# A change to a kernel

A Trainium2 kernel in raw Bass. Each change is traced through the code before it is run; then its result is given, and at the end why.

## The inputs

From the reference program:

~~~python
D_MODEL = 1024
BATCH = 1
SEQ = 1024
DEPTH = 2
GRID_W = 64
CTX_LEN = 256
N_HEADS = 8
QK_NOPE_DIM = 64
QK_ROPE_DIM = 32
QK_HEAD_DIM = QK_NOPE_DIM + QK_ROPE_DIM
V_HEAD_DIM = 64
Q_LORA_RANK = 256
KV_LORA_RANK = 128
MLA_WIDTH = N_HEADS * V_HEAD_DIM
ROPE_AXIS_DIM = QK_ROPE_DIM // 2
ROPE_BASE = 10000.0
Q_BLOCK = 128
FOURIER_GROUPS = 4
FOURIER_GROUP_DIM = 128
FOURIER_WIDTH = FOURIER_GROUPS * FOURIER_GROUP_DIM
MIX_WIDTH = MLA_WIDTH + FOURIER_WIDTH
IN_PROJ_WIDTH = Q_LORA_RANK + KV_LORA_RANK + QK_ROPE_DIM + FOURIER_WIDTH
N_EXPERTS = 16
N_EXPERT_GROUPS = 4
EXPERTS_PER_GROUP = N_EXPERTS // N_EXPERT_GROUPS
TOP_K = 2
D_EXPERT = 256
EXPERT_BLOCK = 128
EPS = 1e-6
kernel_name = "hymba_mla_fnet_grouped_moe_dit"
_drawn_inputs = setup_inputs
def setup_inputs(seed: int = 0) -> dict:
    key = jax.random.key(seed)
    ks = jax.random.split(key, 24)
    D, L, E = D_MODEL, DEPTH, N_EXPERTS
    nrm = lambda k, shape, fan_in: jax.random.normal(k, shape, jnp.float32) * fan_in ** -0.5
    gain = lambda k, shape: 1.0 + 0.02 * jax.random.normal(k, shape, jnp.float32)
    return {
        "x": jax.random.normal(ks[0], (BATCH, SEQ, D), jnp.float32),
        "c": jax.random.normal(ks[1], (BATCH, D), jnp.float32),
        "ctx": jax.random.normal(ks[2], (BATCH, CTX_LEN, D), jnp.float32),
        "c_ctx": jax.random.normal(ks[3], (D,), jnp.float32),
        "w_ada": nrm(ks[4], (L, D, 6 * D), D) * 0.5,
        "b_ada": 0.01 * jax.random.normal(ks[5], (L, 6 * D), jnp.float32),
        "norm_mix": gain(ks[6], (L, D)),
        "norm_ffn": gain(ks[7], (L, D)),
        "w_in": nrm(ks[8], (L, D, IN_PROJ_WIDTH), D),
        "q_a_norm": gain(ks[9], (L, Q_LORA_RANK)),
        "w_q_b": nrm(ks[10], (L, Q_LORA_RANK, N_HEADS * QK_HEAD_DIM), Q_LORA_RANK),
        "kv_a_norm": gain(ks[11], (L, KV_LORA_RANK)),
        "w_kv_b": nrm(ks[12], (L, KV_LORA_RANK, N_HEADS * (QK_NOPE_DIM + V_HEAD_DIM)), KV_LORA_RANK),
        "q_norm": gain(ks[13], (L, QK_HEAD_DIM)),
        "k_norm": gain(ks[14], (L, QK_HEAD_DIM)),
        "w_fourier": nrm(ks[15], (L, FOURIER_GROUPS, FOURIER_GROUP_DIM, FOURIER_GROUP_DIM), FOURIER_GROUP_DIM),
        "w_out": nrm(ks[16], (L, MIX_WIDTH, D), MIX_WIDTH),
        "router_w": nrm(ks[17], (D, E), D),
        "router_bias": 0.01 * jax.random.normal(ks[18], (E,), jnp.float32),
        "w_gate": nrm(ks[19], (L, E, D, D_EXPERT), D),
        "w_up": nrm(ks[20], (L, E, D, D_EXPERT), D),
        "w_down": nrm(ks[21], (L, E, D_EXPERT, D), D_EXPERT),
    }
def setup_inputs(seed=0):
    import zlib
    import numpy as np
    out = dict(_drawn_inputs(seed))
    spreads = {}
    factors = {'ctx': 3.375,
     'norm_mix': 3.587,
     'q_a_norm': 8.0,
     'kv_a_norm': 4.187,
     'q_norm': 8.0,
     'k_norm': 8.0}
    for name, (base, spread) in spreads.items():
        noise = np.random.default_rng([zlib.crc32(name.encode()), seed]).standard_normal(out[name].shape)
        drawn = base * np.exp(spread * noise) if base else spread * noise
        out[name] = __import__('jax').numpy.asarray(drawn.astype(out[name].dtype))
    for name, factor in factors.items():
        out[name] = (out[name] * factor).astype(out[name].dtype)
    return out
~~~

## The kernel

This version passes the check below. Parts that the changes do not touch are left out, as marked.

~~~python
from contextlib import ExitStack
import numpy as np
import concourse.bass as bass
from concourse import mybir
P = 128
D = 1024
KD = D // P
SEQ, CTX = 1024, 256
LAT_TILES, CTX_TILES = SEQ // P, CTX // P
TILES = CTX_TILES + LAT_TILES
TOK = TILES * P
DEPTH = 2
# ... lines 13 to 16 left out
FG, FD = 4, 128
# ... lines 18 to 37 left out
def constant_tile():
# ... lines 39 to 42 left out
    put("ident", np.eye(P))
# ... lines 44 to 75 left out
def build_backbone(nc, x, c, ctx, c_ctx, w_ada, b_ada, norm_mix, norm_ffn, w_in, q_a_norm, w_q_b,
                   kv_a_norm, w_kv_b, q_norm, k_norm, w_fourier, w_out, router_w, router_bias,
                   w_gate, w_up, w_down, cst, tid, out):
    es = ExitStack()
    with es:
        def sb(name, shape, dt=F32):
            return es.enter_context(nc.sbuf_tensor(name, shape, dt))
        def sem(name):
            return es.enter_context(nc.semaphore(name))
        def dram(name, shape, dt=F32):
            return nc.dram_tensor(name, shape, dt, kind="Internal").ap()
        rows_d = dram("rows_d", (DEPTH, 2, 6 * D))
        qT_d = dram("qT_d", (TILES, QK, HEADS * P))
        xmid_d = dram("xmid_d", (TOK, D))
        xnext_d = dram("xnext_d", (TOK, D))
        f_d = dram("f_d", (TOK, D))
        NBMAX = 2 * TOK // P + NE
        ids_d = dram("ids_d", (NBMAX * P, 1), I32)
        yb_d = dram("yb_d", (NBMAX * P, D))
# ... lines 95 to 98 left out
        ident = k("ident")
        KV = sb("KV", [P, 15360])
        ZO = sb("ZO", [P, TILES * FW])
        R1 = sb("R1", [P, 13312])
        R2 = sb("R2", [P, 11776])
        TID = sb("TID", [P, TILES], I32)
        PR = sb("PR", [67, DEPTH, P])
        PCOL = sb("PCOL", [P, DEPTH, 67])
        CR = sb("CR", [KD, 2, P])
        CE = sb("CE", [KD, 2, P])
        SC = sb("SC", [P, KD, 2])
        MOD = sb("MOD", [P, DEPTH, 2, 48])
        ROWS = sb("ROWS", [96, P])
        GN = sb("GN", [P, DEPTH, 2, QK])
        WF = sb("WF", [P, FG * FD])
        FM = sb("FM", [P, 2, FG * FD])
        RW = sb("RW", [P, KD, NE])
# ... lines 116 to 119 left out
        FB = sb("FB", [1, NE], I32)
        BE = sb("BE", [1, NBMAX], I32)
        DST = sb("DST", [P, 2, TILES], I32)
        WT = sb("WT", [P, 2, TILES])
        IDS = sb("IDS", [P, NBMAX], I32)
        IDX = sb("IDX", [P, 4], I32)
        PS = es.enter_context(nc.psum_tensor("PS", [P, 8, 512], F32))
        def bank(b, lo=0, hi=512):
# ... lines 128 to 134 stand in the diff
        wqb = R1[:, 7424:8960].rearrange("p (k n) -> p k n", k=2)
        wkv = R1[:, 8960:9984]
        UV = R1[:, 0:8192].rearrange("p (z g n) -> p z g n", z=2, g=FG)
        FT = R1[:, 8192:13312].rearrange("p (g n) -> p g n", g=FG)
        wout = R1[:, 0:8192].rearrange("p (k n) -> p k n", k=KD)
        def take(sizes):
            o, views = 0, []
            for s in sizes:
                views.append(R2[:, o:o + s])
                o += s
            assert o <= 11776, o
# ... lines 146 to 152 stand in the diff
        dst_ = sem("dve_step")
        ast_ = sem("act_step")
        pst_ = sem("pool_step")
        pool_turns = sem("pool_turns")
        x_in, wb_in = sem("x_in"), sem("wb_in")
        xstd, xrstd, xn_ready, xT_ps, hT_ready = sem("xstd"), sem("xrstd"), sem("xn_ready"), sem("xT_ps"), sem("hT_ready")
        z_ps, c_ps, z_ready, c_ready, cstd = sem("z_ps"), sem("c_ps"), sem("z_ready"), sem("c_ready"), sem("cstd")
        crstd, cn_ready, cTn_ps, cT_ready, qkv_ps = sem("crstd"), sem("cn_ready"), sem("cTn_ps"), sem("cT_ready"), sem("qkv_ps")
        qv_ready, k_ready, kr_ready = sem("qv_ready"), sem("k_ready"), sem("kr_ready")
        wsq, wss, wstd, wg_ready, wr_ready = sem("wsq"), sem("wss"), sem("wstd"), sem("wg_ready"), sem("wr_ready")
        qkT_ps, q_staged, kT_ready, q_stored = sem("qkT_ps"), sem("q_staged"), sem("kT_ready"), sem("q_stored")
        wf_in, fm_ps, fm_ready, y_ready = sem("wf_in"), sem("fm_ps"), sem("fm_ready"), sem("y_ready")
        uv_ps, uv_act, uv_dve, ft_ps, ft_ready = sem("uv_ps"), sem("uv_act"), sem("uv_dve"), sem("ft_ps"), sem("ft_ready")
        qs_in = [sem(f"qs_in{h}") for h in range(HEADS)]
        s_ps, nmax, p_ready, rinv, o_ps, o_ready = (sem("s_ps"), sem("nmax"), sem("p_ready"), sem("rinv"),
                                                    sem("o_ps"), sem("o_ready"))
        pT_ps = [sem(f"pT_ps{i}") for i in range(3)]
        pT_ready = [sem(f"pT_ready{i}") for i in range(3)]
        CS = CTX_TILES * HEADS
        wo_in, rd_in, xd_in = sem("wo_in"), sem("rd_in"), [sem("xd_in0"), sem("xd_in1")]
        o_staged, oT_ps, oT_ready, fx_ready, op_ps = sem("o_staged"), sem("oT_ps"), sem("oT_ready"), sem("fx_ready"), sem("op_ps")
        gx_ready, x1_ready, fstd, f0_ready, f_ready = sem("gx_ready"), sem("x1_ready"), sem("fstd"), sem("f0_ready"), sem("f_ready")
        xm_out, f_out, fT_ps, fTa, fTd, rt_ps = [sem("xm_out0"), sem("xm_out1")], [sem("f_out0"), sem("f_out1")], sem("fT_ps"), sem("fTa"), sem("fTd"), sem("rt_ps")
        rw_in, lexp, M_ready, rk_ps, dest_ready = sem("rw_in"), sem("lexp"), sem("M_ready"), sem("rk_ps"), sem("dest_ready")
        id0_ready, id0_out, ids_out, ids_in, idf_ready, ids_ps, ids_ready = (sem("id0_ready"), sem("id0_out"), sem("ids_out"), sem("ids_in"),
                                                                  sem("idf_ready"), sem("ids_ps"), sem("ids_ready"))
        we_in = [sem("we_in0"), sem("we_in1")]
        idx_ready, xg_in = sem("idx_ready"), [sem("xg_in0"), sem("xg_in1")]
        bT_ps, bTa, bTd, gu_ps, gexp, act_ready, aT_ps, aT_ready, yb_ps, yba, ybd = (
            sem("bT_ps"), sem("bTa"), sem("bTd"), sem("gu_ps"), sem("gexp"), sem("act_ready"), sem("aT_ps"),
            sem("aT_ready"), sem("yb_ps"), sem("yba"), sem("ybd"))
        yb_out = [sem("yb_out0"), sem("yb_out1")]
        g2_in, y_in, xm_in, xo_ready, xo_out = sem("g2_in"), [sem("y_in0"), sem("y_in1")], [sem("xm_in0"), sem("xm_in1")], sem("xo_ready"), [sem("xo_out0"), sem("xo_out1")]
        cmb = sem("cmb")
        block = es.enter_context(nc.Block())
        def ge(eng, s, v):
            if not isinstance(v, int) or v > 0:
                eng.wait_ge(s, v)
# ... lines 191 to 193 left out
            def add(self, ins):
                ins.then_inc(self.s, 1)
                self.n += 1
# ... lines 197 to 201 left out
        def loop(eng, chain, lo, hi, body):
            if chain is None:
                with eng.Fori(lo // 2, hi // 2) as j:
                    body(2 * j, j, 0)
                    body(2 * j + 1, j, 1)
                return
            b0, n0 = chain.base, chain.n
            per = count(chain, body)
            with eng.Fori(lo // 2, hi // 2) as j:
                chain.base = b0 + n0 + (j - lo // 2) * per
                chain.n = 0
                body(2 * j, j, 0)
                body(2 * j + 1, j, 1)
                assert chain.n == per, (chain.n, per)
            chain.base, chain.n = b0, n0 + (hi // 2 - lo // 2) * per
        def count(chain, body):
            return 2 * body.steps
        def mixer_steps(eng, chain, step):
# ... lines 220 to 222 left out
            loop(eng, chain, 2, TILES - 2, step)
# ... lines 224 to 227 left out
        def context_steps(l, attend, ahead):
# ... lines 229 to 233 left out
            ahead(*after[0])
            ahead(*after[1])
# ... lines 236 to 238 left out
        def lat_steps(attend, n, tile, last):
            for h in range(HEADS):
                nxt = None if last and h >= HEADS - 2 else (n + (h >= HEADS - 2), (h + 2) % HEADS, TILES)
                attend(n, h, TILES, tile, nxt)
        (xbuf, xn, hT_, c0, c1, cn, cT_, Wr, Wq, Wg, rt, qst_) = take(
            [D, D, D, CW, CW, 384, 384, 2 * HEADS * QK, 2 * HEADS * QK, 2 * HEADS * QK, 512, HEADS * P])
        csb = [c0, c1]
        hT = hT_.rearrange("p (k n) -> p k n", k=KD)
# ... lines 247 to 255 left out
        xd0, xd1, Ost, mx0, mx1, tg, ff0, ff1, fTb = take([D, D, 512, D, D, D, D, D, D])
        xd, mx = [xd0, xd1], [a.rearrange("p (k n) -> p k n", k=KD) for a in (mx0, mx1)]
        fr = [ff0, ff1]
        fT = fTb.rearrange("p (k n) -> p k n", k=KD)
        xg0, xg1, bt0, bt1, Es, Rs, a0, a1, at0, yo0, yo1 = take([D, D, D, D, DE, DE, DE, DE, DE, D, D])
        xg, bT = [xg0, xg1], [a.rearrange("p (k n) -> p k n", k=KD) for a in (bt0, bt1)]
# ... lines 262 to 264 left out
        G2, ya0, ya1, yb0, yb1, xm0, xm1 = take([2 * D, D, D, D, D, D, D])
# ... lines 266 to 269 left out
        G6v, GSv, GW, NBL, NBI_, PE1, PE2, CB, CB2, IDF, USE, ORD, ORD2 = [R2[:, 2048 + o:2048 + o + n] for o, n in
            ((0, 240), (240, 40), (280, 40), (320, 16), (336, 16), (352, 16), (368, 16), (384, 576), (960, 40), (1000, 128), (1400, 16), (1416, 16), (1432, 16))]
        NBI = NBI_.bitcast(I32)
        IDR = R2[:, 3200:3200 + P].bitcast(I32)
        IDG = R2[:, 3328:3328 + 40]
        def mirrored(n):
            return 3 * (min(n, 20) // 5) + max(0, min(n, 20) % 5 - 2)
        def first_tile(l):
            return 0 if l == 0 else CTX_TILES
        def nblocks(l):
            return 2 * (TILES - first_tile(l)) + NE
        @block.sync
        def _(sp):
            sp.sem_inc(we_in[1], 16)
            sp.sem_inc(q_stored, 16)
            sp.dma_start(CST[:], cst[:, :]).then_inc(cst_in, 16)
            sp.dma_start(CR[:, 0, :], c.rearrange("a (k n) -> (a k) n", k=KD)).then_inc(cin, 16)
            sp.dma_start(CR[:, 1, :], c_ctx.rearrange("(k n) -> k n", k=KD)).then_inc(cin, 16)
            for l in range(DEPTH):
                sp.dma_start(PR[0:48, l, :], b_ada[l].rearrange("(k n) -> k n", n=P)).then_inc(prm_in, 16)
                sp.dma_start(PR[48:56, l, :], norm_mix[l].rearrange("(k n) -> k n", n=P)).then_inc(prm_in, 16)
                sp.dma_start(PR[56:64, l, :], norm_ffn[l].rearrange("(k n) -> k n", n=P)).then_inc(prm_in, 16)
# ... lines 292 to 308 stand in the diff
            sp.dma_start(RW[:], router_w.rearrange("(k p) e -> p k e", p=P)).then_inc(rw_in, 16)
# ... lines 310 to 332 stand in the diff
                def step(t, h, u, cur=True, nxt=True, qkv=True, qt=True, l=l, B=B):
                    if nxt:
                        ge(sp, xn_ready, B + t + 1)
                        if l > 0:
                            src = xnext_d[bass.ds((t + 1) * P, P), :]
                        elif isinstance(t, int) and t + 1 < CTX_TILES:
                            src = ctx[0, (t + 1) * P:(t + 2) * P, :]
                        else:
                            src = x[0, bass.ds((t + 1 - CTX_TILES) * P, P), :]
                        sp.dma_start(xbuf, src).then_inc(x_in, 16)
                    if qt:
                        sp.wait_ge(q_staged, B + t - 1)
                        sp.dma_start(qT_d[bass.ds(t - 2, 1)].rearrange("a d n -> (a d) n"), qst_[0:QK, :]).then_inc(q_stored, 16)
# ... lines 346 to 348 left out
                def qload(n, tile, h):
                    if not isinstance(n, int) or n > QB:
                        sp.wait_ge(s_ps, HEADS * (n - 1) + h + 1)
                    sp.dma_start(QS[0:QK, h, :], qT_d[bass.ds(tile, 1), :, h * P:(h + 1) * P].rearrange("a d n -> (a d) n")
# ... lines 353 to 357 left out
                    for t in range(CTX_TILES):
                        for h in range(HEADS):
                            qload(n0 + t, t, h)
                    n0 += CTX_TILES
                for h in range(HEADS):
                    qload(n0, CTX_TILES, h)
                sp.wait_ge(ft_ps, (12 if l == 0 else 20))
                sp.dma_start(wout, w_out[l].rearrange("(k p) n -> p k n", p=P)).then_inc(wo_in, 16)
# ... lines 366 to 371 stand in the diff
                for s in range(2):
                    sp.dma_start(rowsD[:, s].rearrange("p v n -> p (v n)"),
                                 rows_d[l, s:s + 1, 2 * D:5 * D].to_broadcast([P, 3 * D])).then_inc(rd_in, 16)
                def load_expert(o, u, l=l):
                    e = sp.value_load(EO[0:1, bass.ds(o, 1)], min_val=0, max_val=NE - 1)
                    w = wslot[u]
                    gu = w[:, 0:KD * 2 * DE].rearrange("p (k z n) -> p k z n", k=KD, z=2)
                    for z, src in ((0, w_gate), (1, w_up)):
                        sp.dma_start(gu[:, :, z, :], src[l, bass.ds(e, 1)].rearrange("a (k p) n -> p (a k) n", p=P)
                                     ).then_inc(we_in[u], 16)
                    sp.dma_start(w[:, KD * 2 * DE:].rearrange("p (k n) -> p k n", n=D),
                                 w_down[l, bass.ds(e, 1)].rearrange("a (k p) n -> p (a k) n", p=P)).then_inc(we_in[u], 16)
                DB = 0 if l == 0 else TILES
                def dstep(t, h, u, l=l, DB=DB, t0=t0):
# ... lines 386 to 388 left out
                    if l > 0:
                        src = xnext_d[bass.ds(t * P, P), :]
                    elif isinstance(t, int) and t < CTX_TILES:
                        src = ctx[0, t * P:(t + 1) * P, :]
                    else:
                        src = x[0, bass.ds((t - CTX_TILES) * P, P), :]
                    sp.dma_start(xd[u], src).then_inc(xd_in[u], 16)
                def dstore(t, h, u, DB=DB, t0=t0):
                    d = t + (DB - t0)
                    sp.wait_ge(x1_ready, d + 1)
                    sp.dma_start(xmid_d[bass.ds(t * P, P), :], xd[u]).then_inc(xm_out[u], 16)
                    sp.wait_ge(f_ready, d + 1)
                    sp.dma_start(f_d[bass.ds(t * P, P), :], fr[u]).then_inc(f_out[u], 16)
# ... lines 402 to 409 left out
                loop(sp, None, CTX_TILES, TILES - 2, dboth)
# ... lines 411 to 415 left out
                NB = nblocks(l)
                sp.wait_ge(ids_out, 16 * 2 * dn)
                sp.dma_start(IDR[0:NB, :], ids_d[0:NB * P].rearrange("(b p) a -> b (p a)", p=P)).then_inc(ids_in, 16)
                BB = 0 if l == 0 else nblocks(0)
                load_expert(0, 0)
                load_expert(1, 1)
                def experts(e, h, u, BB=BB):
                    fb = sp.value_load(FB[0:1, bass.ds(e - 1, 1)], min_val=0, max_val=NBMAX)
# ... lines 424 to 429 stand in the diff
                for s in range(2):
                    sp.dma_start(G2[:, s], rows_d[l, s:s + 1, 5 * D:6 * D].to_broadcast([P, D])).then_inc(g2_in, 16)
                def cload(t, h, u, DB=DB, t0=t0):
                    hh = h + (DB - t0) // 2
                    ge(sp, xo_out[u], 16 * hh)
                    sp.dma_start(xm[u], xmid_d[bass.ds(t * P, P), :]).then_inc(xm_in[u], 16)
                def cstore(t, h, u, DB=DB, t0=t0, l=l):
                    sp.wait_ge(xo_ready, t + (DB - t0) + 1)
                    dst = xnext_d[bass.ds(t * P, P), :] if l == 0 else out[0, bass.ds((t - CTX_TILES) * P, P), :]
# ... lines 439 to 444 left out
                loop(sp, None, t0, TILES - 2, cboth)
# ... lines 446 to 452 left out
        def _(pe):
            pe.wait_ge(cst_in, 16)
            pe.wait_ge(prm_in, 16 * 5 * DEPTH)
            pe.wait_ge(csilu, 1)
            for s in range(2):
                mm = pe.transpose(bank(7, 8 * s, 8 * s + 8), CR[:, s, :], ident[0:KD, 0:KD])
            mm.then_inc(cT_ps, 1)
            for l in range(DEPTH):
                mm = pe.transpose(bank(6, P * l, P * l + 67), PR[:, l, :], ident[0:67, 0:67])
# ... lines 462 to 491 stand in the diff
                        ge(pe, z_ready, B + t)
                        for kk in range(KD):
                            mm = pe.matmul(bank(3), hT[:, kk, :], win[:, kk, CW:INW], start=(kk == 0), stop=(kk == KD - 1))
                        mm.then_inc(z_ps, 1)
                        ge(pe, cstd, B + t)
                        for kk in range(KD):
                            mm = pe.matmul(bank(2, 0, CW), hT[:, kk, :], win[:, kk, 0:CW], start=(kk == 0), stop=(kk == KD - 1))
                        mm.then_inc(c_ps, 1)
                    if qt:
                        pe.wait_ge(wr_ready, B + t - 1)
                        for hh in range(2 * HEADS):
                            mm = pe.transpose(PS[0:QK, 4 + hh // 4, (hh % 4) * P:(hh % 4 + 1) * P], W3[2][:, hh, :], ident)
                        mm.then_inc(qkT_ps, 1)
                    if nxt:
                        pe.wait_ge(xn_ready, B + t + 2)
                        for kk in range(KD):
                            mm = pe.transpose(bank(kk // 4, (kk % 4) * P, (kk % 4 + 1) * P), xn[:, kk * P:(kk + 1) * P], ident)
                        mm.then_inc(xT_ps, 1)
                    if qkv:
# ... lines 511 to 514 left out
                        for kk in range(2):
                            pe.matmul(bank(4, 0, 480), cT[:, kk, :], wqb[:, kk, 0:480], start=(kk == 0), stop=(kk == 1))
                        for kk in range(2):
                            pe.matmul(bank(5, 0, 288), cT[:, kk, :], wqb[:, kk, 480:768], start=(kk == 0), stop=(kk == 1))
                        pe.matmul(bank(6), cT[:, 2, :], wkv[:, 0:512], start=True, stop=True)
                        pe.matmul(bank(7), cT[:, 2, :], wkv[:, 512:1024], start=True, stop=True).then_inc(qkv_ps, 1)
                    if cur:
# ... lines 522 to 524 left out
                        for kk in range(3):
                            mm = pe.transpose(bank(5, kk * P, (kk + 1) * P), cn[:, kk * P:(kk + 1) * P], ident)
# ... lines 527 to 534 left out
                for g in range(FG):
# ... lines 536 to 548 left out
                for g in range(FG):
# ... lines 550 to 557 left out
                if l == 0:
                    pe.wait_ge(y_ready, 2)
                    for g in range(FG):
# ... lines 561 to 568 left out
                    for g in range(FG):
# ... lines 570 to 626 left out
                def project(t, u, DB=DB, t0=t0):
# ... lines 628 to 631 left out
                    for half in range(2):
                        for kk in range(KD):
                            mm = pe.matmul(bank(2 * u + half), mx[u][:, kk, :], wout[:, kk, half * 512:(half + 1) * 512],
                                           start=(kk == 0), stop=(kk == KD - 1))
                    mm.then_inc(op_ps, 1)
                def route(t, u, DB=DB, t0=t0):
# ... lines 638 to 641 left out
                    for kk in range(KD):
                        mm = pe.transpose(bank(5 + kk // 4, (kk % 4) * P, (kk % 4 + 1) * P), fr[u][:, kk * P:(kk + 1) * P], ident)
# ... lines 644 to 646 left out
                    for kk in range(KD):
                        mm = pe.matmul(PS[:, 7, bass.ds(t * NE, NE)], fT[:, kk, :], RW[:, kk, :], start=(kk == 0), stop=(kk == KD - 1))
                    mm.then_inc(rt_ps, 1)
                def dstep(t, h, u, first=False, last=False):
                    project(t, u)
                    if not last:
# ... lines 653 to 658 left out
                loop(pe, None, t0 + 2, TILES - 2, dstep)
                dstep(TILES - 2, 0, 0)
                dstep(TILES - 1, 0, 1, last=True)
# ... lines 662 to 666 left out
                NB = nblocks(l)
                pe.wait_ge(idf_ready, l + 1)
                pe.transpose(bank(2, 0, NB), IDF[0:NB, :], ident[0:NB, 0:NB]).then_inc(ids_ps, 1)
                pe.wait_ge(ids_ready, l + 1)
                BB = 0 if l == 0 else nblocks(0)
                def btrans(b, h, u, BB=BB):
# ... lines 673 to 675 left out
                    for kk in range(KD):
                        mm = pe.transpose(bank(kk // 4, (kk % 4) * P, (kk % 4 + 1) * P), xg[u][:, kk * P:(kk + 1) * P], ident)
                    mm.then_inc(bT_ps, 1)
                def gate_up(b, e, u, BB=BB, l=l):
# ... lines 680 to 685 left out
                    for kk in range(KD):
                        mm = pe.matmul(bank(2 + u), bT[u][:, kk, :], KV[:, bass.ds(off + kk * 512, 512)],
                                       start=(kk == 0), stop=(kk == KD - 1))
                    mm.then_inc(gu_ps, 1)
                def down(b, e, u, BB=BB):
                    pe.wait_ge(act_ready, BB + b + 1)
                    ge(pe, aT_ready, BB + b)
                    for kk in range(2):
                        mm = pe.transpose(bank(4, kk * P, (kk + 1) * P), aa[u][:, kk * P:(kk + 1) * P], ident)
# ... lines 695 to 698 left out
                    off = (e % 2) * WSLOT + KD * 2 * DE
                    for half in range(2):
                        for kk in range(2):
                            mm = pe.matmul(bank(5 + half), aT[:, kk, :], KV[:, bass.ds(off + kk * D + half * 512, 512)],
                                           start=(kk == 0), stop=(kk == 1))
                    mm.then_inc(yb_ps, 1)
                def expert_of(b):
                    return pe.value_load(BE[0:1, bass.ds(b, 1)], min_val=0, max_val=NE - 1)
# ... lines 707 to 715 left out
                    btrans(2 * j + 3, j + 1, 1)
                    down(2 * j + 1, e1, 1)
                pair(0)
                with pe.Fori(1, NB // 2 - 1) as j:
                    pair(j)
                e0, e1 = expert_of(NB - 2), expert_of(NB - 1)
                gate_up(NB - 1, e1, 1)
                down(NB - 2, e0, 0)
# ... lines 724 to 729 stand in the diff
            for l in range(DEPTH):
# ... lines 731 to 736 stand in the diff
                        ge(act, wss, B + t - 1)
                        ge(act, xrstd, B + t + 1)
                        act.activation(Wq[:, 0:D], xbuf, ACT.Square, scale=1.0 / 32, accum_out=sm[:, 0:1]).then_inc(ast_, 1)
                        nch = ch.n
                        ch.n += 1
                        ch.wait()
                        act.activation(sm[:, 1:2], sm[:, 0:1], ACT.Sqrt, bias=EPSC[:, 0:1]).then_inc(xstd, 1)
                    if cur:
                        act.wait_ge(z_ps, B + t + 1)
                        act.activation(ZO[:, bass.ds(t * FW, FW)], bank(3), ACT.Copy).then_inc(z_ready, 1)
# ... lines 747 to 749 left out
                        act.activation(csb[u], bank(2, 0, CW), ACT.Copy).then_inc(c_ready, 1)
# ... lines 751 to 756 left out
                    if qt:
                        act.wait_ge(qkT_ps, B + t - 1)
                        ge(act, q_stored, 16 * (B + t - 2) + 16)
                        act.activation(qst[0:QK, 0:4, :].rearrange("p h n -> p (h n)"), PS[0:QK, 4, :], ACT.Copy)
                        act.activation(qst[0:QK, 4:8, :].rearrange("p h n -> p (h n)"), PS[0:QK, 5, :], ACT.Copy).then_inc(q_staged, 1)
                    if qkv:
                        act.wait_ge(qkv_ps, B + t)
                        ge(act, wg_ready, B + t - 1)
                        act.activation(Wr[:, 0:480], bank(4, 0, 480), ACT.Copy).then_inc(ast_, 1)
                        act.activation(Wr[:, 480:768], bank(5, 0, 288), ACT.Copy).then_inc(ast_, 1)
                        act.wait_ge(k_ready, B + t)
                        for i in range(2):
                            ins = act.activation(V[:, bass.ds((t - 1) * 512 + i * 256, 256)].rearrange("p (h d) -> p h d", h=4),
                                                 bank(6 + i).rearrange("p (h d) -> p h d", h=4)[:, :, NOPE:], ACT.Copy)
# ... lines 771 to 781 left out
                for g in range(FG):
                    for r in (0, 4, 2, 1, 3):
                        act.wait_ge(uv_ps, 28 * l + n + 1)
                        act.activation(UV[:, :, g, r:SEQ:8], bank(n % 4, 0, 256).rearrange("p (z m) -> p z m", z=2),
                                       ACT.Copy).then_inc(uv_act, 1)
                        n += 1
                for m in range(8):
# ... lines 789 to 793 left out
                    act.activation(FT[:, g, CTX + chk * 512:CTX + (chk + 1) * 512], bank(4 + m % 4), ACT.Copy).then_inc(ft_ready, 1)
                if l == 0:
                    for g in range(FG):
                        for i in range(2):
                            act.wait_ge(uv_ps, n + 1)
                            act.wait_ge(ft_ps, 8)
                            act.activation(UV[:, :, g, i:CTX:2], bank(n % 4, 0, 256).rearrange("p (z m) -> p z m", z=2),
                                           ACT.Copy, scale=2.0).then_inc(uv_act, 1)
                            n += 1
                def soft(n, h, nk):
# ... lines 804 to 806 left out
                    act.activation(pr[h % 2][:, 0:nk * P], PS[:, b:b + 3, :].rearrange("p b n -> p (b n)")[:, 0:nk * P], ACT.Exp,
                                   bias=sm[:, 50 + h % 2:51 + h % 2], scale=SCALE, accum_out=sm[:, 52 + h % 2:53 + h % 2]
                                   ).then_inc(p_ready, 1)
                def attend(n, h, nk, tile, nxt):
                    s = HEADS * n + h
                    if nk > 4:
                        act.wait_ge(pT_ps[1], s + 1 - CS)
                        act.activation(pT[h % 2][:, 4:8, :].rearrange("p j n -> p (j n)"), bank(7), ACT.Copy).then_inc(pT_ready[1], 1)
                    act.wait_ge(rinv, s + 1)
                    act.wait_ge(o_ps, s + 1)
                    act.activation(ZO[:, bass.ds(tile * 512 + h * VDIM, VDIM)], bank(7, 0, VDIM), ACT.Copy,
# ... lines 818 to 821 left out
                with act.Fori(0, LAT_TILES - 1) as j:
# ... lines 823 to 825 left out
                def oev(t, u, DB=DB, t0=t0):
# ... lines 827 to 829 left out
                    act.activation(mx[u][:, 0:4, :].rearrange("p k n -> p (k n)"), bank(4), ACT.Copy).then_inc(oT_ready, 1)
# ... lines 831 to 838 left out
                def fTev(t, u, DB=DB, t0=t0):
# ... lines 840 to 842 left out
                    act.activation(fT[:, 0:4, :].rearrange("p k n -> p (k n)"), bank(5), ACT.Copy).then_inc(fTa, 1)
# ... lines 844 to 873 left out
                def bev(b, u, BB=BB):
                    act.wait_ge(bT_ps, BB + b + 1)
                    ge(act, gu_ps, BB + b - 1)
                    act.activation(bT[u][:, 0:4, :].rearrange("p k n -> p (k n)"), bank(0), ACT.Copy).then_inc(bTa, 1)
# ... lines 878 to 881 left out
                def yev(b, h, u, BB=BB):
                    act.wait_ge(yb_ps, BB + b + 1)
                    ge(act, yb_out[u], 16 * (h + BB // 2))
                    act.activation(yo[u][:, 0:512], bank(5), ACT.Copy).then_inc(yba, 1)
                    act.wait_ge(yba, BB + b + 1)
                    act.wait_ge(ybd, BB + b + 1)
                    act.dma_start(yb_d[bass.ds(b * P, P), :], yo[u]).then_inc(yb_out[u], 16)
# ... lines 889 to 905 left out
        def _(pool):
# ... lines 907 to 911 left out
            for l in range(DEPTH):
                B = TILES * l
                t0 = first_tile(l)
                if l == 0:
                    pool.wait_ge(gn_in, 16 * 2 * DEPTH)
                def step(t, h, u, cur=True, nxt=True, qkv=True, qt=True, B=B, l=l):
                    if nxt:
# ... lines 919 to 922 left out
                        pool.tensor_scalar(xn, xbuf, sm[:, 2:3], None, ALU.mult).then_inc(xn_ready, 1)
                    if cur:
# ... lines 925 to 929 left out
                        pool.tensor_scalar(cn[:, QR:384], csb[u][:, QR:384], sm[:, 9:10], None, ALU.mult).then_inc(cn_ready, 1)
                    if qkv:
# ... lines 932 to 935 left out
                        pool.tensor_copy(W4[0][:, 1, :, NOPE:QK],
                                         csb[1 - u][:, 384:CW].unsqueeze(1).to_broadcast([P, HEADS, ROPE])).then_inc(kr_ready, 1)
# ... lines 938 to 950 left out
                def stage(t, u, DB=DB, t0=t0):
# ... lines 952 to 954 left out
                    pool.tensor_copy(Ost, ZO[:, bass.ds(t * 512, 512)]).then_inc(o_staged, 1)
                    ge(pool, op_ps, d - 1)
                    carry()
                    pool.tensor_copy(mx[u][:, 4:8, :], FT[:, :, bass.ds(t * P, P)]).then_inc(fx_ready, 1)
# ... lines 959 to 967 left out
                def dpool(t, h, u, last=False):
                    if not last:
# ... lines 970 to 974 left out
                loop(pool, None, t0 + 2, TILES - 2, dpool)
                dpool(TILES - 2, TILES // 2 - 1, 0)
                dpool(TILES - 1, TILES // 2 - 1, 1, last=True)
# ... lines 978 to 984 left out
                for kk in range(2):
                    for t in range(t0, TILES):
                        pool.indirect_dma_start(ids_d, bass.IndirectOffsetOnAxis(ap=DST[:, kk, t:t + 1], axis=0),
                                                TID[:, t:t + 1], None).then_inc(ids_out, 16)
                NB = nblocks(l)
                BB = 0 if l == 0 else nblocks(0)
                pool.wait_ge(ids_ready, l + 1)
                def gather(b, h, u, BB=BB):
# ... lines 993 to 996 left out
                    pool.tensor_copy(IDX[:, u:u + 1], IDS[:, bass.ds(b, 1)]).then_inc(idx_ready, 1)
                    pool.wait_ge(idx_ready, BB + b + 1)
                    carry()
                    pool.indirect_dma_start(xg[u], None, f_d, bass.IndirectOffsetOnAxis(ap=IDX[:, u:u + 1], axis=0)).then_inc(xg_in[u], 16)
                gather(0, 0, 0)
                gather(1, 0, 1)
                loop(pool, None, 2, NB, gather)
                pool.wait_ge(yb_ps, BB + NB)
                for u in range(2):
                    pool.wait_ge(yb_out[u], 16 * (BB + NB) // 2)
                def cg(t, h, u, DB=DB, t0=t0):
# ... lines 1008 to 1012 left out
                    for kk in range(2):
                        pool.tensor_copy(IDX[:, 2 * kk + u:2 * kk + u + 1], DST[:, kk, bass.ds(t, 1)]).then_inc(pst_, 1)
# ... lines 1015 to 1017 left out
                    for kk, dst in enumerate((ya[u], yb[u])):
                        pool.indirect_dma_start(dst, None, yb_d, bass.IndirectOffsetOnAxis(ap=IDX[:, 2 * kk + u:2 * kk + u + 1], axis=0)
# ... lines 1020 to 1024 left out
                loop(pool, pc, CTX_TILES, TILES, cg)
# ... lines 1026 to 1028 left out
        def _(dve):
            ch = Chain(dve, dst_)
            ch(dve.memset(EPSC[:], EPS))
            dve.wait_ge(cexp, 1)
            ch(dve.tensor_scalar(CE[:], CE[:], 1.0, None, ALU.add))
            ch(dve.reciprocal(CE[:], CE[:]))
            dve.tensor_tensor(CR[:], CR[:], CE[:], ALU.mult).then_inc(csilu, 1)
            dve.wait_ge(cT_ps, 1)
            dve.tensor_copy(SC[:].rearrange("p k s -> p s k"), bank(7, 0, 16).rearrange("p (s k) -> p s k", s=2)).then_inc(sc_ready, 1)
# ... lines 1038 to 1060 stand in the diff
                def step(t, h, u, cur=True, nxt=True, qkv=True, qt=True, B=B, l=l):
                    if nxt:
                        dve.wait_ge(xstd, B + t + 2)
                        ge(dve, xn_ready, B + t + 1)
                        dve.reciprocal(sm[:, 2:3], sm[:, 1:2]).then_inc(xrstd, 1)
                    if cur:
                        dve.wait_ge(cstd, B + t + 1)
                        ge(dve, cn_ready, B + t)
                        dve.reciprocal(sm[:, 8:10], sm[:, 6:8]).then_inc(crstd, 1)
                    if qt:
                        dve.wait_ge(qkT_ps, B + t - 1)
                        for i in range(2):
                            ins = dve.tensor_copy(kT[0:QK, 4 * i:4 * i + 4, bass.ds((t - 2) * P, P)],
                                                  PS[0:QK, 6 + i, :].rearrange("p (h n) -> p h n", h=4))
                        ins.then_inc(kT_ready, 1)
                    if nxt:
# ... lines 1077 to 1079 left out
                        for kk in range(KD):
                            ins = dve.tensor_scalar(hT[:, kk, :], bank(kk // 4, (kk % 4) * P, (kk % 4 + 1) * P),
                                                    MOD[:, l, s, 8 + kk:9 + kk], MOD[:, l, s, kk:kk + 1], ALU.mult, ALU.add)
# ... lines 1083 to 1091 left out
                    if cur:
                        dve.wait_ge(cTn_ps, B + t + 1)
                        ge(dve, qkv_ps, B + t)
                        for kk in range(3):
                            ins = dve.tensor_scalar(cT[:, kk, :], bank(5, kk * P, (kk + 1) * P), PCOL[:, l, 64 + kk:65 + kk], None, ALU.mult)
                        ins.then_inc(cT_ready, 1)
                    if qkv:
# ... lines 1099 to 1103 left out
                        ch(dve.tensor_tensor(W3[2], W3[2], sm[:, 32:48].unsqueeze(2).to_broadcast([P, 2 * HEADS, QK]), ALU.mult))
                        rot = W3[2][:, :, NOPE:QK]
                        rcos = CST[:, bass.ds(_AT["rc"][0] + (t - 1) * ROPE, ROPE)]
                        rsin = CST[:, bass.ds(_AT["rs"][0] + (t - 1) * ROPE, ROPE)]
# ... lines 1108 to 1110 left out
                        for q in range(2):
                            for a in range(2):
                                ch.add(dve.tensor_tensor(t4[:, :, a, q, :], r4[:, :, a, 1 - q, :],
                                                         s4[:, a, q, :].unsqueeze(1).to_broadcast([P, 2 * HEADS, 8]), ALU.mult))
                        ch.wait()
                        ch(dve.tensor_tensor(rot, rot, rcos.unsqueeze(1).to_broadcast([P, 2 * HEADS, ROPE]), ALU.mult))
# ... lines 1117 to 1134 left out
                for o, src, sg, add in ((4, 1024, rh, 0), (5, 1536, rh, 1024), (6, 1024, -rh, 0)):
                    ch.add(dve.scalar_tensor_tensor(Yf[:, o * 512:(o + 1) * 512], z[:, src:src + 512], sg, Fd[:, add:add + 512], ALU.mult, ALU.add))
                ch(dve.scalar_tensor_tensor(Yf[:, 7 * 512:], z[:, 1536:2048], rh, Fd[:, 1024:1536], ALU.mult, ALU.subtract))
                dve.sem_inc(y_ready, 1)
                n = 0
                for g in range(FG):
                    for r in (0, 4, 2, 1, 3):
                        dve.wait_ge(uv_ps, 28 * l + n + 1)
                        dve.wait_ge(uv_act, 28 * l + n + 1)
                        if r not in (0, 4):
                            src = bank(n % 4, 0, 256).rearrange("p (z m) -> p z m", z=2)
                            for zz in range(2):
                                ins = dve.tensor_scalar(UV[:, zz, g, 8 - r:SEQ:8][:, ::-1], src[:, zz, :], (1.0, -1.0)[zz], None, ALU.mult)
# ... lines 1148 to 1164 left out
                def vmax(n, h, nk):
# ... lines 1166 to 1169 left out
                    dve.tensor_scalar(sm[:, 50 + h % 2:51 + h % 2], sm[:, 48 + h % 2:49 + h % 2], -SCALE, None, ALU.mult).then_inc(nmax, 1)
# ... lines 1171 to 1192 left out
                def gated(t, u, DB=DB, t0=t0):
                    d = t + (DB - t0)
                    s = 1 if isinstance(t, int) and t < CTX_TILES else 0
                    dve.wait_ge(op_ps, d + 1)
                    ge(dve, fstd, d)
                    ge(dve, x1_ready, d)
                    dve.tensor_tensor(tg.rearrange("p (a n) -> p a n", a=2), PS[:, 2 * u:2 * u + 2, :],
                                      rowsD[:, s, 0, :].rearrange("p (a n) -> p a n", a=2), ALU.mult).then_inc(gx_ready, 1)
# ... lines 1201 to 1206 left out
                def dvd(t, h, u, last=False, first=False, DB=DB, t0=t0):
# ... lines 1208 to 1212 left out
                    dve.scalar_tensor_tensor(fr[u], xd[u], sm[:, 2:3], rowsD[:, s, 2, :], ALU.mult, ALU.mult).then_inc(f0_ready, 1)
# ... lines 1214 to 1326 left out
                def silu(b, u, BB=BB):
# ... lines 1328 to 1333 left out
                    dve.tensor_tensor(aa[u], Rs, up, ALU.mult).then_inc(act_ready, 1)
# ... lines 1335 to 1338 left out
                def yevd(b, h, u, BB=BB):
                    dve.wait_ge(yb_ps, BB + b + 1)
                    ge(dve, yb_out[u], 16 * (h + BB // 2))
                    dve.tensor_copy(yo[u][:, 512:D], bank(6)).then_inc(ybd, 1)
# ... lines 1343 to 1366 left out
                def comb(t, h, u, DB=DB, t0=t0):
# ... lines 1368 to 1374 left out
                    dve.tensor_tensor(xm[u], xm[u], ya[u], ALU.add).then_inc(xo_ready, 1)
                    dve.wait_ge(xo_ready, t + (DB - t0) + 1)
# ... lines 1377 to 1400 left out
~~~

## The check

Each version is built for the chip and then run in the instruction-level simulator with its race detector on. The run must end, and the outputs must be finite and agree with the reference within bounds. A version can fail by a data race, a semaphore race, a deadlock, NaN or inf, wrong values, a read of memory that it has not written, or a refusal by the build. The simulator fills memory that was never written with NaN and refuses most reads of bytes that still belong to an earlier tile.

## Change 1, to the kernel above

~~~diff
--- before.py
+++ after.py
@@ -128,7 +128,9 @@
             return PS[:, b, lo:hi]
         kT = KV[:, 0:HEADS * TOK].rearrange("p (h n) -> p h n", h=HEADS)
         V = KV[:, 10240:15360]
-        wada = [KV[:, 4096 * u:4096 * (u + 1)].rearrange("p (k n) -> p k n", k=KD) for u in range(2)]
+        ADP = 6 * D // 512
+        wada = [KV[:, 4096 * u:4096 * (u + 1)].rearrange("p (k n) -> p k n", k=KD) for u in range(3)]
+        arow = [R2[0:2, 10240 + 512 * u:10752 + 512 * u] for u in range(3)]
         wslot = [KV[:, WSLOT * u:WSLOT * (u + 1)] for u in range(2)]
         rowsD = KV[:, 9216:15360].rearrange("p (s v n) -> p s v n", s=2, v=3)
         win = R1[:, 0:KD * INW].rearrange("p (k n) -> p k n", k=KD)
@@ -146,7 +148,8 @@
             return views
         cst_in, cin, prm_in, gn_in = sem("cst_in"), sem("cin"), sem("prm_in"), sem("gn_in")
         cexp, csilu, cT_ps, sc_ready = sem("cexp"), sem("csilu"), sem("cT_ps"), sem("sc_ready")
-        ada_in = [sem("ada_in0"), sem("ada_in1")]
+        ada_in = [sem(f"ada_in{u}") for u in range(3)]
+        arow_ready, arow_out, raw_in, raw_ps = sem("arow_ready"), [sem(f"arow_out{u}") for u in range(3)], sem("raw_in"), sem("raw_ps")
         ada_mm, mod_done, rows_ps, rows_ready, rows_out = (sem("ada_mm"), sem("mod_done"), sem("rows_ps"),
                                                            sem("rows_ready"), sem("rows_out"))
         prm_ps, prm_ready = sem("prm_ps"), sem("prm_ready")
@@ -292,17 +295,6 @@
                 sp.dma_start(PR[64:66, l, :], q_a_norm[l].rearrange("(k n) -> k n", n=P)).then_inc(prm_in, 16)
                 sp.dma_start(PR[66:67, l, :], kv_a_norm[l].rearrange("(k n) -> k n", n=P)).then_inc(prm_in, 16)
             for l in range(DEPTH):
-                def ada(t, h, u, l=l):
-                    ge(sp, ada_mm, 12 * l + t - 1)
-                    sp.dma_start(wada[u], w_ada[l].rearrange("(k p) n -> p k n", p=P)[:, :, bass.ds(t * 512, 512)]
-                                 ).then_inc(ada_in[u], 16)
-                if l == 0:
-                    ada(0, 0, 0)
-                    ada(1, 0, 1)
-                    loop(sp, None, 2, 12, ada)
-                else:
-                    loop(sp, None, 0, 12, ada)
-            for l in range(DEPTH):
                 sp.dma_start(GN[:, l, 0, :], q_norm[l:l + 1, :].to_broadcast([P, QK])).then_inc(gn_in, 16)
                 sp.dma_start(GN[:, l, 1, :], k_norm[l:l + 1, :].to_broadcast([P, QK])).then_inc(gn_in, 16)
             sp.dma_start(TID[:], tid[:, :]).then_inc(rw_in, 16)
@@ -310,23 +302,23 @@
             sp.dma_start(RB[:], router_bias.rearrange("(a e) -> a e", a=1).to_broadcast([P, NE])).then_inc(rw_in, 16)
             sp.wait_ge(id0_ready, 1)
             sp.dma_start(ids_d.rearrange("(b p) a -> b (p a)", p=P), IDR[0:NBMAX, :]).then_inc(id0_out, 16)
+            def mixer_weights(l):
+                sp.dma_start(WF[:].rearrange("p (g d) -> p g d", g=FG), w_fourier[l].rearrange("g c d -> c g d")).then_inc(wf_in, 16)
+                sp.dma_start(win, w_in[l].rearrange("(k p) n -> p k n", p=P)).then_inc(wb_in, 16)
+                sp.dma_start(wqb, w_q_b[l].rearrange("(k p) n -> p k n", p=P)).then_inc(wb_in, 16)
+                sp.dma_start(wkv, w_kv_b[l]).then_inc(wb_in, 16)
             for l in range(DEPTH):
                 B = TILES * l
                 t0 = first_tile(l)
+                if l == 0:
+                    mixer_weights(0)
+                for u in range(3):
+                    sp.wait_ge(arow_out[u], 16 * (ADP // 3) * (l + 1))
                 if l > 0:
-                    ge(sp, xo_ready, TILES)
-                    sp.wait_ge(op_ps, TILES)
-                if l == 0:
-                    sp.wait_ge(rows_ready, 1)
-                    sp.dma_start(rows_d[0].rearrange("s (j n) -> (s j) n", n=P), ROWS[:]).then_inc(rows_out, 16)
                     sp.wait_ge(rows_out, 16)
-                    sp.wait_ge(rows_ready, 2)
-                    sp.dma_start(rows_d[1].rearrange("s (j n) -> (s j) n", n=P), ROWS[:]).then_inc(rows_out, 16)
-                    sp.wait_ge(rows_out, 32)
-                sp.dma_start(win, w_in[l].rearrange("(k p) n -> p k n", p=P)).then_inc(wb_in, 16)
-                sp.dma_start(wqb, w_q_b[l].rearrange("(k p) n -> p k n", p=P)).then_inc(wb_in, 16)
-                sp.dma_start(wkv, w_kv_b[l]).then_inc(wb_in, 16)
-                sp.dma_start(WF[:].rearrange("p (g d) -> p g d", g=FG), w_fourier[l].rearrange("g c d -> c g d")).then_inc(wf_in, 16)
+                sp.dma_start(ROWS[:], rows_d[l].rearrange("s (j n) -> (s j) n", n=P)).then_inc(raw_in, 16)
+                sp.wait_ge(rows_ready, l + 1)
+                sp.dma_start(rows_d[l].rearrange("s (j n) -> (s j) n", n=P), ROWS[:]).then_inc(rows_out, 16)
                 if l > 0:
                     sp.wait_ge(xo_out[0], 16 * TILES // 2)
                     sp.wait_ge(xo_out[1], 16 * TILES // 2)
@@ -366,6 +358,7 @@
                 with sp.Fori(1, LAT_TILES) as j:
                     for h in range(HEADS):
                         qload(j + n0, j + CTX_TILES, h)
+                sp.wait_ge(rows_out, 16 * (l + 1))
                 nq = n0 + LAT_TILES
                 sp.wait_ge(o_ps, HEADS * nq)
                 sp.wait_ge(o_ready, HEADS * nq)
@@ -424,6 +417,8 @@
                     sp.wait_ge(yb_ps, fb + BB)
                     load_expert(e, u)
                 loop(sp, None, 2, NE, experts)
+                if l == 0:
+                    mixer_weights(1)
                 sp.wait_ge(yb_ps, BB + NB)
                 sp.wait_ge(yb_out[0], 16 * (BB + NB) // 2)
                 sp.wait_ge(yb_out[1], 16 * (BB + NB) // 2)
@@ -462,30 +457,31 @@
             mm.then_inc(prm_ps, 1)
             pe.wait_ge(sc_ready, 1)
             for l in range(DEPTH):
-                def ada(t, h, u, l=l):
-                    pe.wait_ge(ada_in[u], 16 * (h + 6 * l + 1))
-                    for j in range(4):
-                        for kk in range(KD):
-                            mm = pe.matmul(PS[:, 5, bass.ds(l * 96 + t * 8 + 2 * j, 2)], wada[u][:, kk, j * P:(j + 1) * P],
-                                           SC[:, kk, :], start=(kk == 0), stop=(kk == KD - 1))
-                    mm.then_inc(ada_mm, 1)
-                loop(pe, None, 0, 12, ada)
-            for l in range(DEPTH):
-                pe.wait_ge(mod_done, l + 1)
-                pe.transpose(PS[0:96, 3 + l, 0:P], MOD[:, l].rearrange("p s j -> p (s j)"), ident).then_inc(rows_ps, 1)
-            for l in range(DEPTH):
                 B = TILES * l
                 t0 = first_tile(l)
-                if l == 0:
-                    pe.wait_ge(rows_ready, 2)
-                pe.wait_ge(wf_in, 16 * (l + 1))
                 if l > 0:
                     pe.wait_ge(yba, nblocks(0))
                     pe.wait_ge(ybd, nblocks(0))
+                def ada(j, l=l):
+                    for u in range(3):
+                        pe.wait_ge(ada_in[u], 16 * (j + (ADP // 3 * l + 1)))
+                        ge(pe, arow_ready, 3 * j + (ADP * l + u - 2))
+                        for kk in range(KD):
+                            mm = pe.matmul(PS[0:2, u, :], SC[:, kk, :], wada[u][:, kk, :], start=(kk == 0), stop=(kk == KD - 1))
+                        mm.then_inc(ada_mm, 1)
+                ada(0)
+                with pe.Fori(1, ADP // 3) as j:
+                    ada(j)
+                pe.wait_ge(raw_in, 16 * (l + 1))
+                pe.transpose(PS[:, 3, 0:96], ROWS[:], ident[0:96, 0:96]).then_inc(raw_ps, 1)
+                pe.wait_ge(mod_done, l + 1)
+                pe.transpose(PS[0:96, 4, 0:P], MOD[:, l].rearrange("p s j -> p (s j)"), ident).then_inc(rows_ps, 1)
+                pe.wait_ge(wf_in, 16 * (l + 1))
                 pe.matmul(bank(6), k("cc"), WF[:], start=True, stop=True)
                 pe.matmul(bank(7), k("nsc"), WF[:], start=True, stop=True).then_inc(fm_ps, 1)
                 pe.wait_ge(fm_ready, l + 1)
                 pe.wait_ge(wb_in, 48 * (l + 1))
+                pe.wait_ge(rows_ready, l + 1)
                 def step(t, h, u, cur=True, nxt=True, qkv=True, qt=True, B=B):
                     if cur:
                         pe.wait_ge(hT_ready, B + t + 1)
@@ -724,6 +720,10 @@
                 down(NB - 1, e1, 1)
         @block.scalar
         def _(act):
+            def ada_load(l, t, u):
+                act.dma_start(wada[u], w_ada[l].rearrange("(k p) n -> p k n", p=P)[:, :, bass.ds(t * 512, 512)]).then_inc(ada_in[u], 16)
+            for u in range(3):
+                ada_load(0, u, u)
             act.wait_ge(dst_, 1)
             act.wait_ge(cin, 32)
             act.activation(CE[:], CR[:], ACT.Exp, scale=-1.0).then_inc(cexp, 1)
@@ -731,6 +731,23 @@
                 B = TILES * l
                 t0 = first_tile(l)
                 ch = Chain(act, ast_) if l == 0 else ch
+                if l > 0:
+                    act.wait_ge(yb_ps, nblocks(0))
+                    for u in range(3):
+                        ada_load(l, u, u)
+                def ada(j, ahead, l=l):
+                    for u in range(3):
+                        act.wait_ge(ada_mm, 3 * j + (ADP * l + u + 1))
+                        if ahead:
+                            ada_load(l, 3 * j + (u + 3), u)
+                        ge(act, arow_out[u], 16 * (j + ADP // 3 * l))
+                        act.activation(arow[u], PS[0:2, u, :], ACT.Copy).then_inc(arow_ready, 1)
+                        act.wait_ge(arow_ready, 3 * j + (ADP * l + u + 1))
+                        act.dma_start(rows_d[l, :, bass.ds((3 * j + u) * 512, 512)], arow[u]).then_inc(arow_out[u], 16)
+                ada(0, True)
+                with act.Fori(1, ADP // 3 - 1) as j:
+                    ada(j, True)
+                ada(ADP // 3 - 1, False)
                 def step(t, h, u, cur=True, nxt=True, qkv=True, qt=True, B=B, l=l):
                     if nxt:
                         act.wait_ge(x_in, 16 * (B + t + 2))
@@ -1038,23 +1055,18 @@
             dve.wait_ge(prm_ps, 1)
             ch(dve.tensor_copy(PCOL[:], bank(6, 0, 2 * P).rearrange("p (l n) -> p l n", l=2)[:, :, 0:67]))
             for l in range(DEPTH):
-                dve.wait_ge(ada_mm, 12 * DEPTH)
-                src = bank(5, 96 * l, 96 * (l + 1)).rearrange("p (j s) -> p s j", s=2)
+                B = TILES * l
+                t0 = first_tile(l)
+                dve.wait_ge(raw_ps, l + 1)
+                src = bank(3, 0, 96).rearrange("p (s j) -> p s j", s=2)
                 ch(dve.tensor_tensor(MOD[:, l], src, PCOL[:, l, 0:48].unsqueeze(1).to_broadcast([P, 2, 48]), ALU.add))
                 for lo, w in ((8, 48), (32, 56)):
                     v = MOD[:, l, :, lo:lo + 8]
-                    last = dve.scalar_tensor_tensor(v, v, 1.0, PCOL[:, l, w:w + 8].unsqueeze(1).to_broadcast([P, 2, 8]), ALU.add, ALU.mult)
-                    ch.add(last)
+                    ch.add(dve.scalar_tensor_tensor(v, v, 1.0, PCOL[:, l, w:w + 8].unsqueeze(1).to_broadcast([P, 2, 8]), ALU.add, ALU.mult))
                 ch.wait()
                 dve.sem_inc(mod_done, 1)
-            for l in range(DEPTH):
                 dve.wait_ge(rows_ps, l + 1)
-                if l:
-                    dve.wait_ge(rows_out, 16)
-                dve.tensor_copy(ROWS[:], PS[0:96, 3 + l, 0:P]).then_inc(rows_ready, 1)
-            for l in range(DEPTH):
-                B = TILES * l
-                t0 = first_tile(l)
+                dve.tensor_copy(ROWS[:], PS[0:96, 4, 0:P]).then_inc(rows_ready, 1)
                 dve.wait_ge(fm_ps, l + 1)
                 dve.tensor_copy(FM[:, 0, :], bank(6))
                 dve.tensor_copy(FM[:, 1, :], bank(7)).then_inc(fm_ready, 1)
~~~

### Trace

1. The diff, in order.
 - View hunk: `wada` gains a third slot, KV columns 0:12288. New `arow`, three [2,512] views at R2 columns 10240:11776. ADP = 12.
 - Semaphores: `ada_in` x3, `arow_ready`, `arow_out` x3, `raw_in`, `raw_ps`.
 - sp: the ada loads go. `mixer_weights` (WF, win, wqb, wkv) runs at the start for layer 0, and after the expert loads for layer 1. New ROWS load and store per layer, and a `rows_out` wait after the query loads.
 - pe: ada is now [2,512] products in banks 0-2, per layer; transposes in banks 3 and 4; a `rows_ready` wait.
 - act: issues the weight loads, copies PSUM to `arow`, stores to `rows_d`.
 - dve: MOD is built per layer from bank 3, ROWS from bank 4.

2. Loop counts for ada.
 - pe, j=0, l=0: `ada_in[u]` >= 16; the `arow_ready` targets are -2, -1, 0, all skipped by `ge`. j=1: `ada_in` 32, `arow_ready` 1, 2, 3. j=3: `ada_in` 64, `arow_ready` 7, 8, 9.
 - Product i = 3j+u reuses the bank of product i-3, which needs i-2 copies; the targets match.
 - act, j=0: `ada_mm` 1, 2, 3, loads t = 3, 4, 5. j=1 and 2 (`Fori(1, 3)`) load 6..11. j=3 loads nothing, with `ada_mm` 10, 11, 12. Twelve loads, four per slot.
 - Layer 1: `ada_in` 16*(j+5), `ada_mm` 13..24, `arow_out` 16*(j+4). All agree with cumulative counts.

3. Can a load overwrite a slot still being read? `act.wait_ge(ada_mm, ...)` stands before `ada_load(l, 3 * j + (u + 3), u)`, and `ada_mm` is attached to the last of the eight matmuls; the Trainium skill's TensorE page says matmuls complete in program order. Each `ada_in[u]` has one DMA in flight, since the next load follows the matmul that waited for the last. No mixed counts arise.

4. `arow` reuse: `ge(act, arow_out[u], 16 * (j + ADP // 3 * l))` precedes the copy, and `act.wait_ge(arow_ready, ...)` precedes the DMA, so the DMA does not run ahead of the activation's write. One store per slot is in flight.

5. Does `arow` overlap live R2 data? The mixer view sums to 3072+832+768+4608+512+1024 = 10816 columns, so `qst_` lies at 9792:10816 and overlaps `arow[0]` and 64 columns of `arow[1]`. act writes qst only after `qkT_ps`, which pe raises after its `rows_ready` wait. That follows `raw_in`, issued by sp after all three `arow_out` waits, so the stores have landed. In layer 1, the earlier qst stores must precede the new `arow` writes; sp's query loads read what those stores wrote, far ahead of the `yb_ps` wait; the exact wait is in lines left out.
 The other printed views end lower: the out-projection at 8704, the experts at 4096+1280+2048 = 7424, the combine at 8192. The attention views are left out, but that phase ends before the expert phase.

6. PSUM in layer 1. pe waits `yba` and `ybd` at nblocks(0) = 36, so banks 5 and 6 are read out. Were banks 0-4 released? `down` waits `act_ready`, which needs the gate/up banks read, and the aT product needs bank 4 evacuated. Banks 0 and 1 feed bT, which gate_up consumed. The last `down` is therefore behind those reads.
 At mixer entry banks 0-2 are covered through `raw_in`, bank 3 by `mod_done`, bank 4 by the new `pe.wait_ge(rows_ready, l + 1)`, banks 6 and 7 by `fm_ready`. No collision is left between act reading bank u and pe writing another bank.

7. KV at layer 1. act waits `yb_ps` at 36 before writing slots that held expert weights, so all PE reads are over. Might an expert load still be in flight? pe's waits on `we_in` are in lines left out, and so is the assignment of padding blocks. If an expert had no block, its load could be unawaited; nothing printed shows that. rowsD at 9216:15360 was already overwritten by expert slot 1. Later kT and V writes follow `wb_in`, `rows_ready` and the ada matmuls on pe.

8. `mixer_weights(1)` moved early, and the removed waits are `xo_ready`, `op_ps`, and `rows_ready`/`rows_out`. R1 0:9984 is overwritten; earlier holders are wout (0:8192) and FT (8192:13312). sp has passed `sp.wait_ge(ids_out, 16 * 2 * dn)`; the scatters use DST for every tile, which needs all routing products, and pe issues each tile's project before its route, so wout reads are done. FT is read by pool into `mx` (`fx_ready`), consumed by project. WF was read by the FM matmul of layer 0, long finished. Widths: 8*928 = 7424, then 8960, 9984; unchanged.
 xbuf for layer 1 still follows the two kept `xo_out` waits; these stores imply `xo_ready`.

9. ROWS and `rows_d`. Twelve [2,512] stores fill `rows_d[l]` with row s, column n. sp waits 64*(l+1) on each `arow_out`, loads ROWS as (s j) x 128, then pe transposes with `ident[0:96, 0:96]` into `PS[:, 3, 0:96]`: column s*48+j, partition p, the value n = 128j+p. dve reads it `(s j)`, the new order, not the old `(j s)`, so MOD keeps its meaning. The bias and the 1+scale terms are applied as before. The row of SC is s = 0 for c and 1 for c_ctx, as in SC's last axis.
 dve overwrites ROWS after `rows_ps`, which follows `raw_ps` on pe. In layer 1 the `rows_out` >= 16 wait protects ROWS from the load. The store then precedes rowsD and G2 through `sp.wait_ge(rows_out, 16 * (l + 1))`.

10. Deadlock? Layer 0: act raises `cexp` before its ada; dve needs it for `csilu`; pe gives `cT_ps`; dve `sc_ready`; pe starts ada. sp reaches the `arow_out` waits after `id0_ready`, which needs only pool. Then raw_in, raw_ps, mod_done, rows_ps, rows_ready in one chain; pe raises fm_ps before it waits for rows_ready, and dve raises rows_ready before it waits for fm_ps. Layer 1: act and pe run ada while dve, sp and pool finish the combine; nothing printed in the combine awaits act's or pe's layer 1 work. No cycle.

11. Legality: matmul outputs are fp32, 512 columns, one bank; `arow` starts at partition 0. The DMAs on act have long contiguous runs and no PSUM operand. Seven semaphores are added; the printed list stays under the 256 on the core, of which some are reserved. `dve.wait_ge(ada_mm, 24)` goes, but `raw_ps` transitively carries it.

12. Weighing: no printed line gives a fault. The riskiest new accesses are the KV loads at layer 1, closed by `act.wait_ge(yb_ps, nblocks(0))`, and the early R1 loads, closed by the `ids_out` wait. Residual doubt lies in the unprinted `we_in` waits and R2 views. The forecast is a pass.

Verdict before the run: it passes the check (chance of passing: 82 in 100).

### Result

The version passed the check.

## Why change 1 passed

A near version failed with a data race:

~~~text
PsumBankConflict: PSUM bank conflict (core 0): PE WRITE(PS) and the earlier Activation READ(PS) both use PSUM bank 0, partitions 0-31, and nothing orders them: the earlier instruction is Activation instruction #6 and engine PE is only synchronized with Activation instructions through #4.
Prior Instruction I-5614 : ACT Activation wait:S[arow_out0]>=R[Activation_tmp_5611] out=[dt.float32@R2_set+10240:[[11776, 2], [1, 512]]] in=[dt.float32@PS_set:[[4096, 2], [1, 512]], 0, 1, 0] func=ActivationFunctionType.Copy  update:S[arow_ready]++1
[cut]
~~~

From that version to this one:

~~~diff
--- before.py
+++ after.py
@@ -463,10 +463,14 @@
                     pe.wait_ge(yba, nblocks(0))
                     pe.wait_ge(ybd, nblocks(0))
-                with pe.Fori(0, ADP // 3) as j:
+                def ada(j, l=l):
                     for u in range(3):
                         pe.wait_ge(ada_in[u], 16 * (j + (ADP // 3 * l + 1)))
+                        ge(pe, arow_ready, 3 * j + (ADP * l + u - 2))
                         for kk in range(KD):
                             mm = pe.matmul(PS[0:2, u, :], SC[:, kk, :], wada[u][:, kk, :], start=(kk == 0), stop=(kk == KD - 1))
                         mm.then_inc(ada_mm, 1)
+                ada(0)
+                with pe.Fori(1, ADP // 3) as j:
+                    ada(j)
                 pe.wait_ge(raw_in, 16 * (l + 1))
                 pe.transpose(PS[:, 3, 0:96], ROWS[:], ident[0:96, 0:96]).then_inc(raw_ps, 1)
@@ -737,9 +741,10 @@
                         if ahead:
                             ada_load(l, 3 * j + (u + 3), u)
-                        act.wait_ge(arow_out[u], 16 * (j + ADP // 3 * l))
+                        ge(act, arow_out[u], 16 * (j + ADP // 3 * l))
                         act.activation(arow[u], PS[0:2, u, :], ACT.Copy).then_inc(arow_ready, 1)
                         act.wait_ge(arow_ready, 3 * j + (ADP * l + u + 1))
                         act.dma_start(rows_d[l, :, bass.ds((3 * j + u) * 512, 512)], arow[u]).then_inc(arow_out[u], 16)
-                with act.Fori(0, ADP // 3 - 1) as j:
+                ada(0, True)
+                with act.Fori(1, ADP // 3 - 1) as j:
                     ada(j, True)
                 ada(ADP // 3 - 1, False)
~~~

The place most easily broken is the reuse of PSUM banks 0-2. Product 3j+u writes `PS[0:2, u, :]`, the bank that act copied three products earlier.

The weight load does not order this. In act's `ada`, `ada_load(...)` is issued after `ada_mm` but before `act.activation(arow[u], PS[0:2, u, :], ACT.Copy)`. So pe's wait on `ada_in[u]` can be met while that copy still reads the bank.

The near version had only that wait. Its message names PE WRITE and Activation READ on bank 0. The read, I-5614, writes R2 column 10240 and waits on `arow_out0`, so it is the copy for u = 0. The PE instruction is not printed; likely it is the next trip's matmul into bank 0. PE was synchronized through Activation #4, and the copy is #6.

`ge(pe, arow_ready, 3 * j + (ADP * l + u - 2))` closes it. At j = 1, l = 0 it asks for 1, 2, 3, one copy for each bank about to be rewritten. At j = 0, l = 0 the targets are -2, -1, 0, and `ada(0)` stands outside the `Fori` so that `ge` can skip them.

The deciding rule comes from the message and the Trainium skill's PSUM page: two engines on one bank and quadrant must be ordered. The chip outcome is not run.

The trace in hindsight. The forecast was right. Step 2 decided it: "Product i = 3j+u reuses the bank of product i-3, which needs i-2 copies; the targets match", though step 12 named KV and R1 loads as riskiest.

Step 7 is false in extent: "rowsD at 9216:15360 was already overwritten by expert slot 1". The printed views make a slot 4096 + 2048 = 6144 columns, so slot 1 is 6144:12288 and covers only 9216:12288 of it.

Step 11 is loose in "`raw_ps` transitively carries it": the first `raw_ps` follows only the 12 products of layer 0, not 24. That is enough, because bank 3 then holds layer 0 alone.

Steps 5, 7, 8 and 10 leaned on left-out lines: the qst store wait, `we_in`, routing order and pool's start. The pass settles these for the simulator run only.

To carry over. When products are moved to a small rotation of PSUM banks, check that the matmul engine waits on the evacuating copy of that bank. A wait on the next weight load does not cover a copy that its engine issues after that load.
